# A change to a kernel

A Trainium2 kernel in Tile for eight cores. Each change is traced through the code before it is run; then its result is given, and at the end why.

## The inputs

From the reference program:

~~~python
D_MODEL = 2048
BATCH = 1
SEQ = 512
DEPTH = 1
HEAD_DIM = 128
ROPE_THETA = 10000.0
BLOCK = 128
A_PATTERNS = ((128, 1), (512, 4), (2048, 16))
A_HEADS_PER_GROUP = 4
A_GROUPS = len(A_PATTERNS)
A_HEADS = A_HEADS_PER_GROUP * A_GROUPS
A_QKV = A_HEADS * HEAD_DIM
A_OUT = A_HEADS_PER_GROUP * HEAD_DIM
B_Q_HEADS = 8
B_KV_HEADS = 2
B_GROUP = B_Q_HEADS // B_KV_HEADS
B_WINDOW = 128
B_Q = B_Q_HEADS * HEAD_DIM
B_KV = B_KV_HEADS * HEAD_DIM
IN_COLS = 3 * A_QKV + B_Q + 2 * B_KV + 2 * D_MODEL
PEER_HEADS = 8
PEER_QDIM = 256
PEER_HALF = PEER_QDIM // 2
N_KEYS = 128
N_EXPERTS = N_KEYS * N_KEYS
PEER_TOPK = 16
PEER_CHUNK = 128
PLE_DIM = 256
LN_EPS = 1e-5
DN_ALPHA = (2 * DEPTH) ** 0.25
DN_BETA = (8 * DEPTH) ** -0.25
kernel_name = "hybrid_dilated_swa_peer_deepnorm"
_drawn_inputs = setup_float32
def setup_float32(seed: int = 0) -> dict:
    key = jax.random.key(0)
    ks = jax.random.split(key, 18)
    f = jnp.float32
    def nrm(k, shape, scale):
        return jax.random.normal(k, shape, f) * scale
    return {
        "x": nrm(ks[0], (BATCH, SEQ, D_MODEL), 1.0),
        "p": nrm(ks[1], (DEPTH, BATCH, SEQ, PLE_DIM), 1.0),
        "w_in": nrm(ks[2], (DEPTH, D_MODEL, IN_COLS), D_MODEL ** -0.5),
        "sinks": nrm(ks[3], (DEPTH, B_Q_HEADS), 0.5),
        "w_branch_a": nrm(ks[4], (DEPTH, A_OUT, D_MODEL), A_OUT ** -0.5),
        "w_branch_b": nrm(ks[5], (DEPTH, B_Q, D_MODEL), B_Q ** -0.5),
        "w_out": nrm(ks[6], (DEPTH, D_MODEL, D_MODEL), DN_BETA * D_MODEL ** -0.5),
        "ln1_g": 1.0 + nrm(ks[7], (DEPTH, D_MODEL), 0.02),
        "ln1_b": nrm(ks[8], (DEPTH, D_MODEL), 0.02),
        "peer_wq": nrm(ks[9], (DEPTH, D_MODEL, PEER_HEADS * PEER_QDIM), D_MODEL ** -0.5),
        "peer_subkeys": nrm(ks[10], (DEPTH, PEER_HEADS, 2, N_KEYS, PEER_HALF), PEER_HALF ** -0.5),
        "peer_u": nrm(ks[11], (DEPTH, N_EXPERTS, D_MODEL), D_MODEL ** -0.5),
        "peer_v": nrm(ks[12], (DEPTH, N_EXPERTS, D_MODEL), DN_BETA * PEER_HEADS ** -0.5),
        "ple_gate": nrm(ks[13], (DEPTH, D_MODEL, D_MODEL), D_MODEL ** -0.5),
        "ple_proj": nrm(ks[14], (DEPTH, PLE_DIM, D_MODEL), DN_BETA * PLE_DIM ** -0.5),
        "ln2_g": 1.0 + nrm(ks[15], (DEPTH, D_MODEL), 0.02),
        "ln2_b": nrm(ks[16], (DEPTH, D_MODEL), 0.02),
    }
def setup_float32(seed=0):
    import zlib
    import numpy as np
    out = dict(_drawn_inputs(seed))
    spreads = {}
    factors = {'sinks': 8.0, 'ln2_g': 2.748, 'ln2_b': 2.901}
    for name, (base, spread) in spreads.items():
        noise = np.random.default_rng([zlib.crc32(name.encode()), seed]).standard_normal(out[name].shape)
        drawn = base * np.exp(spread * noise) if base else spread * noise
        out[name] = __import__('jax').numpy.asarray(drawn.astype(out[name].dtype))
    for name, factor in factors.items():
        out[name] = (out[name] * factor).astype(out[name].dtype)
    return out
def setup_inputs():
    return {k: jnp.asarray(v).astype(jnp.bfloat16) for k, v in setup_float32(0).items()}
~~~

## The kernel

This version passes the check below. Parts that the changes do not touch are left out, as marked.

~~~python
import numpy as np
import concourse.bass as bass
import concourse.tile as tile
from concourse import mybir
from concourse.kernels.custom_comms import mesh
BF = mybir.dt.bfloat16
F32 = mybir.dt.float32
U32 = mybir.dt.uint32
ALU = mybir.AluOpType
ACTF = mybir.ActivationFunctionType
AX = mybir.AxisListType
RG = [list(range(8))]
ALPHA = float(2.0 ** 0.25)
SCALE = float(128.0 ** -0.5)
# ... lines 15 to 51 left out
    ident = np.eye(128, dtype=np.float32)
    swap = np.roll(ident, 64, axis=0)
    ones = np.full((128, 128), 1.0 / 2048, np.float32)
    iota = np.tile(np.arange(128, dtype=np.float32)[None, :], (128, 1))
# ... lines 56 to 59 left out
def kernel(tc, ins, outs):
# ... lines 61 to 71 left out
    pid = nc.partition_id()
    par = pid % 2
    slot = pid // 2
    kvh = pid // 4
    x_d = ins["x"][0]
    w_d = ins["w_in"][0]
    with ExitStack() as es:
        cst = es.enter_context(tc.tile_pool(name="cst", bufs=1))
        blk = es.enter_context(tc.tile_pool(name="blk", bufs=22))
        b8 = es.enter_context(tc.tile_pool(name="b8", bufs=6))
        wk = es.enter_context(tc.tile_pool(name="wk", bufs=2))
        dr = es.enter_context(tc.tile_pool(name="dr", bufs=1, space=bass.MemoryType.DRAM))
        ps = es.enter_context(tc.tile_pool(name="ps", bufs=2, space=bass.MemoryType.PSUM))
        flip = [0]
        def evac(out, in_, scale=None, act=False):
            flip[0] += 1
            if act or flip[0] % 2:
                if scale is None:
                    nc.scalar.copy(out, in_)
                else:
                    nc.scalar.mul(out, in_, scale)
            else:
                if scale is None:
                    nc.vector.tensor_copy(out, in_)
                else:
                    nc.vector.tensor_scalar(out, in_, scale, None, ALU.mult)
        def mm():
            return ps.tile([128, 512], F32, name="mm", tag="mm", bufs=4)
        def aux():
            return ps.tile([128, 512], F32, name="aux", tag="aux", bufs=2)
        def auxt():
            return ps.tile([128, 8, 128], BF, name="auxt", tag="aux", bufs=2)
        def utr():
            return ps.tile([128, 8, 128], BF, name="utr", tag="utr", bufs=2)
        def b4(shape, dt, name):
            return blk.tile(shape, dt, name=name, tag="blk")
        def t8(shape, dt, name):
            return b8.tile(shape, dt, name=name, tag="b8")
        def sm2(shape, dt, name):
            return wk.tile(shape, dt, name=name, tag="t2", bufs=6)
# ... lines 112 to 117 left out
        def ag(out, in_):
            mesh.tile_mesh_allgather_device(tc, out, in_, "R p f -> S p R f", replica_groups=RG, stream=stream())
        with tc.manual_schedule(engines={mybir.EngineType.PE}):
            clock = [0.0]
            later = []
            def after(delay, cost, fn):
                later.append((clock[0] + delay, len(later), cost, fn))
            def due(limit):
                while True:
                    ready = [e for e in later if e is not None and e[0] <= limit]
                    if not ready:
                        return
                    e = min(ready, key=lambda z: (z[0], z[1]))
                    later[e[1]] = None
                    clock[0] = max(clock[0], e[0]) + e[2]
                    e[3]()
            def pe(cost, fn, arrive=0.0):
                due(max(clock[0], arrive))
                clock[0] = max(clock[0], arrive)
                fn()
                clock[0] += cost
            fillers = []
            def hold(dst, src):
                nc.vector.tensor_copy(dst, src)
            def fill():
                while any(e is not None for e in later):
                    nxt = min(e[0] for e in later if e is not None)
                    if nxt <= clock[0] or not fillers:
                        due(max(nxt, clock[0]))
                    else:
# ... lines 148 to 165 stand in the diff
                for h in range(2):
                    t = b4([128, 8, 256], BF, "wpair")
                    if src is not None:
                        hold(t[0:1, 0, 0:1], src)
                    nc.sync.dma_start(out=t[:], in_=v[:, h * 8:(h + 1) * 8, :])
# ... lines 171 to 187 stand in the diff
            nc.sync.dma_start(out=snk_b[:], in_=ins["sinks"][0:1, :].to_broadcast([128, 1]))
# ... lines 189 to 196 stand in the diff
                for h in range(2):
                    t = utr() if h else auxt()
                    for k in range(8):
# ... lines 200 to 213 stand in the diff
            hT = [None, None]
# ... lines 215 to 237 stand in the diff
            sel = cst.tile([8, 128], BF, name="sel")
# ... lines 239 to 246 stand in the diff
            nc.sync.dma_start(out=wbb[:], in_=ins["w_branch_b"][0].rearrange("(k p) c -> p k c", p=128))
            for k in range(2):
# ... lines 249 to 280 stand in the diff
                return ap.rearrange("p (a b m) -> p a b m", a=2, b=4)
            def roped(src, tab, dst, in_blocks):
                n, w = src.shape[1], src.shape[2]
                a = wk.tile([128, 2, 768], BF, name="ra", tag="ra")
# ... lines 285 to 287 left out
                def second():
# ... lines 289 to 303 left out
            tab_t, tab_o, tab_ox = rp[:, :, 0:512], rp[:, :, 512:768], rp[:, :, 512:1024]
            qB = cst.tile([128, 512], BF, name="qB")
# ... lines 306 to 311 left out
            vA1 = cst.tile([128, 2, 128], BF, name="vA1")
            vA2 = cst.tile([128, 2, 128], BF, name="vA2")
            zf = zrn[:].rearrange("p r t -> p (r t)")
            def consume_a():
# ... lines 316 to 331 stand in the diff
                v_ = sm2([128, 512], BF, "v_")
                vz = sm2([128, 512], BF, "vz")
                nc.vector.tensor_copy(vz[:], zf[:, bass.ds(3072 + kvh * 512, 512)])
                nc.vector.tensor_copy(blocks(v_[:]), halves(vz[:]))
                after(2.5, 0.3, lambda: tokens_major(v_[:], 4, vB))
# ... lines 337 to 342 stand in the diff
                n = len(pieces)
                w = n * 128
                sm = wk.tile([128, 896], F32, name="sm", tag="w4", bufs=3)
                mx = wk.tile([128, 5], F32, name="mx", tag="mx", bufs=6)
                for c0 in range(0, n, 4):
                    s = mm()
                    m1 = min(n, c0 + 4)
# ... lines 350 to 362 left out
                def second():
# ... lines 364 to 398 left out
            def attend_b(b):
                pcs = [(nat(qB, b), nat(kB, kb), vB[:, kb, :]) for kb in ((b - 1, b) if b else (0,))]
                attend("b", pcs, mb[:, (0 if b else 128):256], snk[:, 0:1], ob_v[:, :, b * 64:(b + 1) * 64],
                       done_b)
            def attend_a(u):
                sl = slice(u * 128, (u + 1) * 128)
                pcs = [(qAt[:, sl], nat(kA0, kb), vA0[:, kb, :]) for kb in ((1, 2, 3) if u else (0, 1))]
                for g in (1, 2):
                    for kb in range(u + 1):
                        qo, ko = g * 256, (g - 1) * 256
# ... lines 409 to 451 stand in the diff
                nc.scalar.copy(skT[:], t[:, 0:2, :])
            def p_table():
                t = utr()
                for tb in range(4):
                    for h in range(2):
                        nc.tensor.transpose(t[:, h * 4 + tb, :], pr[:, tb, h * 128:(h + 1) * 128], ident)
                for c in range(2):
# ... lines 459 to 471 stand in the diff
                    for c in range(16):
# ... lines 473 to 480 stand in the diff
                    nc.vector.tensor_tensor(y, y, mv[:, 2:3, :].to_broadcast(shp), ALU.subtract)
                    nc.vector.tensor_tensor(y, y, lnp[:, gi, :].unsqueeze(2).to_broadcast(shp), ALU.mult)
                    nc.vector.reciprocal(mv[:, 1, :], mv[:, 1, :])
# ... lines 484 to 493 stand in the diff
                for i in range(8):
                    nc.tensor.matmul(y[:, 256:512], wbr[1][:, i, c * 128:(c + 1) * 128],
                                     orB[:, i, :].rearrange("p (r t) -> p r t", r=8)[:, :, hs], start=i == 0, stop=i == 7)
                for j in range(4):
# ... lines 498 to 513 stand in the diff
                for r in range(8):
                    nc.tensor.matmul(q[:], ident, mr[:, r, :], start=r == 0, stop=r == 7)
                y = h1f[:, :, hs]
                nc.vector.scalar_tensor_tensor(y, xm[:, :, hs], ALPHA, q[:].rearrange("p (c t) -> p c t", c=16), ALU.mult, ALU.add)
                h1s = wk.tile([128, 16, 32], BF, name="h1s", tag="h1s", bufs=1)
# ... lines 519 to 527 stand in the diff
            ti = cst.tile([128, 4, 2, 16], U32, name="ti")
            bv = cst.tile([128, 4, 16], F32, name="bv")
            bi = cst.tile([128, 4, 16], U32, name="bi")
            gs = cst.tile([128, 4, 2], F32, name="gs")
# ... lines 532 to 534 left out
            gr = [None, None]
            def top16(vals, idx, src, scratch):
                nc.vector.max(vals[:, 0:8], src)
                nc.vector.max_index(idx[:, 0:8], vals[:, 0:8], src)
# ... lines 539 to 552 stand in the diff
                    q = aux()
                    for c in range(2):
                        nc.tensor.matmul(q[:, c * 128:(c + 1) * 128], qT[:, c, tl * 128:(tl + 1) * 128], skT[:, c, :], start=True, stop=True)
# ... lines 556 to 567 left out
                hb = slice(2 * h, 2 * h + 2)
# ... lines 569 to 603 left out
            def one_hot(h, t0, kr, gsd):
                oh = wk.tile([128, 2, 128, 8], BF, name="oh", tag="w4", bufs=3)
                for c in range(2):
                    nc.vector.tensor_tensor(oh[:, c], kr[:, c:c + 1, t0:t0 + 8].to_broadcast([128, 128, 8]), iota8, ALU.is_equal)
                nc.vector.tensor_tensor(oh[:, 0], oh[:, 0], kr[:, 2:3, t0:t0 + 8].to_broadcast([128, 128, 8]), ALU.mult)
# ... lines 609 to 615 stand in the diff
                evac(act=True, out=gsd[:].rearrange("p s l t -> p (s l) t")[:, :, a:a + 4], in_=q[:].rearrange("p (t i) -> p i t", t=4))
                if a == 28:
                    g = t8([128, 8, 16, 32], BF, "gr")
# ... lines 619 to 622 left out
            def embed(c, pls):
# ... lines 624 to 634 left out
                for h in range(2):
                    hc = slice(h * 256, (h + 1) * 256)
                    nc.vector.scalar_tensor_tensor(pls[h][:, :, c, :], th[:, hc].rearrange("p (s t) -> p s t", s=8), 1.0,
                                                   r[:, hc].rearrange("p (s t) -> p s t", s=8), ALU.add, ALU.mult)
# ... lines 639 to 696 stand in the diff
                if ec < 16:
                    t = b4([128, 2048], BF, "vt")
                    nc.sync.dma_start(out=t[:], in_=ins["peer_v"][0][ec * 128:(ec + 1) * 128, :])
                    vt.append(t)
            def row_tables():
                q = aux()
# ... lines 703 to 743 stand in the diff
                return outs[0][0].rearrange("(r4 t a) d -> a r4 t d", r4=4, t=64, a=2)[a][:, b * 16:(b + 1) * 16, :]
            def v_part(b, c4, snd):
                q = mm()
# ... lines 747 to 753 left out
            def finish_block(b, rcv):
# ... lines 755 to 764 left out
                def stats():
                    m = aux()
                    nc.tensor.matmul(m[:, 0:2], tok[:], st2[:], start=True, stop=True)
                    mv = wk.tile([128, 4], F32, name="mv2", tag="mv2")
# ... lines 769 to 793 left out
~~~

## The check

Each version is built for the chip and then run in the instruction-level simulator with its race detector on. The run must end, and the outputs must be finite and agree with the reference within bounds. A version can fail by a data race, a semaphore race, a deadlock, NaN or inf, wrong values, a read of memory that it has not written, or a refusal by the build. The simulator fills memory that was never written with NaN and refuses most reads of bytes that still belong to an earlier tile. Tile gives a tile its slot at its first write; tiles of one tag take their slots in the order in which the code first writes them, while other ready work may be reordered; a deadlock over slots is found when the kernel is built. The race detector takes semaphore waits and drains, with what follows from them, as order. Queue order serves between TensorE's matmuls and transposes, except in the row-tile case below; on another engine it does not order a compute instruction's write after an earlier compute instruction's read, whatever the distance. It also counts as data races, when nothing orders them, two engines on one PSUM bank and 32-partition quadrant, reads included; two matmuls from different row tiles of one tiling mode into one bank and quadrant; and two Pool instructions in which different Q7 cores both read or both write the same 16 partitions, the cores being counted from each operand's start partition. A wait on an engine's compute instruction covers its earlier compute instructions. Most reads of SBUF or PSUM bytes last written under another tensor's name are refused, padding included.

## Change 1, to the kernel above

~~~diff
--- before.py
+++ after.py
@@ -148,18 +148,40 @@
                         cost, fn = fillers.pop(0)
                         fn()
                         clock[0] += cost
+            def pairs(ap):
+                return ap.bitcast(F32)
             cc = cst.tile([128, 512], BF, name="cc")
             nc.scalar.dma_start(out=cc[:], in_=c_d[:, :])
             ident, swap, ones, iota = (cc[:, i * 128:(i + 1) * 128] for i in range(4))
-            xr = []
+            xr, wqd = [], []
+            v = w_d[:, bass.ds(pid * 512, 512)].rearrange("(k p) c -> p k c", p=128)
+            def load_quad(h):
+                t = b4([128, 4, 512], BF, "wqd")
+                nc.sync.dma_start(out=t[:], in_=v[:, h * 4:(h + 1) * 4, :])
+                wqd.append(t)
             for tb in range(4):
                 t = b4([128, 2048], BF, "xr")
                 nc.sync.dma_start(out=t[:], in_=x_d[tb * 128:(tb + 1) * 128, :])
                 xr.append(t)
+                if tb == 0:
+                    load_quad(0)
+            load_quad(1)
+            load_quad(2)
             def load_mat(col):
                 t = b4([128, 16, 128], BF, "wm")
                 nc.sync.dma_start(out=t[:], in_=w_d[:, bass.ds(col, 128)].rearrange("(k p) c -> p k c", p=128))
                 return t
+            def load_rows(dram, src=None):
+                res = []
+                v = dram.rearrange("(a c i s) n -> a i c s n", a=4, c=8, s=2)
+                for h in range(2):
+                    t = b4([128, 8, 256], BF, "wrows")
+                    if src is not None:
+                        hold(t[0:1, 0, 0:1], src)
+                    for a in range(4):
+                        nc.sync.dma_start(out=t[a * 32:(a + 1) * 32].rearrange("p (c s) n -> p c s n", s=2), in_=v[a][:, h * 4:(h + 1) * 4])
+                    res.append(t)
+                return lambda k, c: res[k // 8][:, k % 8, c * 128:(c + 1) * 128]
             def load_pair(dram, src=None):
                 res = []
                 v = dram.rearrange("(k p) c -> p k c", p=128)
@@ -171,17 +193,12 @@
                     res.append(t)
                 return lambda k, c: res[k // 8][:, k % 8, c * 128:(c + 1) * 128]
             w_sn = load_mat(4096 + pid * 128 + kvh * 1024)
+            load_quad(3)
             rp = b4([128, 2, 1024], BF, "rp")
             nc.sync.dma_start(out=rp[:, :, 0:512], in_=rope_d[:, :, :].rearrange("a p t -> p a t"))
             nc.sync.dma_start(out=rp[:, :, 512:768], in_=rope_d[:, :, bass.ds(par * 256, 256)].rearrange("a p t -> p a t"))
             nc.sync.dma_start(out=rp[:, :, 768:1024], in_=rope_d[:, :, bass.ds(256 - par * 256, 256)].rearrange("a p t -> p a t"))
             w_qB = load_mat(4608 + pid * 128)
-            wqd = []
-            v = w_d[:, bass.ds(pid * 512, 512)].rearrange("(k p) c -> p k c", p=128)
-            for h in range(4):
-                t = b4([128, 4, 512], BF, "wqd")
-                nc.sync.dma_start(out=t[:], in_=v[:, h * 4:(h + 1) * 4, :])
-                wqd.append(t)
             mb = cst.tile([128, 256], BF, name="mb")
             nc.sync.dma_start(out=mb[:], in_=mb_d[:, :])
             snk_b = cst.tile([128, 1], BF, name="snk_b")
@@ -189,8 +206,10 @@
             ma = b4([128, 1408], BF, "ma")
             nc.sync.dma_start(out=ma[:], in_=ma_d[bass.ds(par, 1), :, :].rearrange("a p t -> p (a t)"))
             snk = cst.tile([128, 2], F32, name="snk")
-            nc.vector.tensor_scalar(snk[:, 0:1], snk_b[:], 1.0 / SCALE, None, ALU.mult)
-            nc.vector.tensor_copy(snk[:, 1:2], snk_b[:])
+            xo = b4([128, 2, 512], BF, "xo")
+            xv = x_d.rearrange("(q b j e) (a f) -> q e a j b f", q=4, b=2, e=2, a=4)
+            for a in range(4):
+                nc.sync.dma_start(out=xo[a * 32:(a + 1) * 32], in_=xv[bass.ds(pid % 4, 1), bass.ds(kvh, 1), a].rearrange("q e j b f -> (q e j) b f"))
             gw = [load_pair(w_d[:, bass.ds(6144 + n * 2048 + pid * 256, 256)]) for n in range(2)]
             xT = [t8([128, 8, 512], BF, "xT") for _ in range(2)]
             def x_block(tb):
@@ -200,14 +219,6 @@
                         nc.tensor.transpose(t[:, k, :], xr[tb][:, (h * 8 + k) * 128:(h * 8 + k + 1) * 128], ident)
                     ov = xT[h][:].rearrange("p k (a m) -> p k a m", a=2)[:, :, :, tb * 64:(tb + 1) * 64]
                     evac(ov, t[:].rearrange("p k (m a) -> p k a m", a=2))
-            for tb in range(4):
-                pe(1.1, lambda tb=tb: x_block(tb), 4.5 + 1.7 * tb)
-            xm = cst.tile([128, 16, 64], BF, name="xm")
-            for h in range(2):
-                nc.vector.tensor_copy(xm[:, h * 8:(h + 1) * 8, :], xT[h][:, :, bass.ds(pid * 64, 64)])
-            iot = cst.tile([128, 128, 8], BF, name="iot")
-            nc.vector.tensor_copy(iot[:], iota.unsqueeze(2).to_broadcast([128, 128, 8]))
-            iota8 = iot[:]
             def xall(k):
                 return xT[k // 8][:, k % 8, :]
             uts, urs, wqs = [], [], []
@@ -215,23 +226,26 @@
             def u_fetch(src=None):
                 if len(urs) < 16:
                     ec = len(urs)
-                    ur = b4([128, 2048], BF, "ur")
+                    ur = b4([128, 4, 512], BF, "ur")
                     if src is not None:
-                        hold(ur[0:1, 0:1], src)
-                    nc.sync.dma_start(out=ur[:], in_=ins["peer_u"][0][ec * 128:(ec + 1) * 128, :])
+                        hold(ur[0:1, 0, 0:1], src)
+                    v = ins["peer_u"][0][ec * 128:(ec + 1) * 128, :].rearrange("(b j) (a f) -> a j b f", b=4, a=4)
+                    for a in range(4):
+                        nc.sync.dma_start(out=ur[a * 32:(a + 1) * 32], in_=v[a])
                     urs.append(ur)
-            def u_load(act=False):
+            def u_load():
                 ec = len(uts)
-                ut = b4([128, 16, 128], BF, "ut")
+                ut = b4([128, 8, 128, 2], BF, "ut")
                 uts.append(ut)
-                for h in range(2):
-                    t = utr()
-                    for k in range(8):
-                        nc.tensor.transpose(t[:, k, :], urs[ec][:, (h * 8 + k) * 128:(h * 8 + k + 1) * 128], ident)
-                    evac(ut[:, h * 8:(h + 1) * 8, :], t[:], act=act or hT[0] is not None)
+                nc.vector.transpose(pairs(ut[:].rearrange("p c e s -> p (c e s)")).rearrange("p (c b j) -> p c b j", c=8, b=4),
+                                    pairs(urs[ec][:].rearrange("p b f -> p (b f)")).rearrange("p (b c i) -> p c b i", b=4, c=8))
                 u_fetch()
             wo = []
-            lnr = cst.tile([64, 128], BF, name="lnr")
+            lnt = b4([128, 512], BF, "lnt")
+            nc.gpsimd.memset(lnt[:], 0.0)
+            for n, nm in enumerate(("ln1_g", "ln1_b")):
+                for a in range(4):
+                    nc.sync.dma_start(out=lnt[a * 32 + n:a * 32 + n + 1, :], in_=ins[nm][0:1, a * 512:(a + 1) * 512])
             lng = cst.tile([8, 2, 256], BF, name="lng")
             for n, nm in enumerate(("ln2_g", "ln2_b")):
                 nc.sync.dma_start(out=lng[:, n, :], in_=ins[nm][0].rearrange("(d f) -> d f", d=8))
@@ -239,8 +253,6 @@
             nc.sync.dma_start(out=sel[:], in_=sel_d[:, :])
             tok = cst.tile([128, 128], F32, name="tok")
             nc.sync.dma_start(out=tok[:], in_=tok_d[:, :])
-            for n, nm in enumerate(("ln1_g", "ln1_b", "ln2_g", "ln2_b")):
-                nc.sync.dma_start(out=lnr[n * 16:(n + 1) * 16, :], in_=ins[nm][0].rearrange("(c p) -> c p", p=128))
             wba = b4([128, 4, 256], BF, "wba")
             nc.sync.dma_start(out=wba[:], in_=ins["w_branch_a"][0].rearrange("(k p) c -> p k c", p=128))
             wbb = b4([128, 8, 256], BF, "wbb")
@@ -249,32 +261,56 @@
                 t = b4([128, 2048], BF, "wo")
                 nc.sync.dma_start(out=t[:], in_=ins["w_out"][0][k * 128:(k + 1) * 128, :])
                 wo.append(t)
+            wop = []
+            def permute_wo():
+                for k in range(2):
+                    t = b4([128, 16, 128], BF, "wop")
+                    for e in range(2):
+                        nc.gpsimd.tensor_scalar(t[:].rearrange("p (c s) (a i) -> p s c a i", s=2, a=4)[:, e],
+                                                wo[k][:].rearrange("p (a c i s) -> p s c a i", a=4, c=8, s=2)[:, e], 0.5, None, ALU.mult)
+                    wop.append(t)
             wbr = [wba, wbb]
             zs = t8([128, 8, 512], BF, "zs")
             zr = t8([128, 8, 512], BF, "zr")
             zsn = sm2([128, 512], BF, "zsn")
             zrn = t8([128, 8, 512], BF, "zrn")
             quads = {}
+            def quad_cols(t, tb):
+                return t.rearrange("p (a b m) -> p b a m", a=2, b=4)[:, tb]
+            def quad_first(tb):
+                for j in range(4):
+                    if tb == 0:
+                        quads[j] = mm()
+                    for k in range(4):
+                        nc.tensor.matmul(quad_cols(quads[j][:], tb), wqd[0][:, k, j * 128:(j + 1) * 128], quad_cols(xall(k), tb), start=tb == 0 and k == 0, stop=False)
             def quad(j, part):
-                if part == 0:
-                    quads[j] = mm()
                 q = quads[j]
                 for k in range(part * 4, part * 4 + 4):
-                    nc.tensor.matmul(q[:], wqd[k // 4][:, k % 4, j * 128:(j + 1) * 128], xall(k), start=k == 0, stop=k == 15)
+                    nc.tensor.matmul(q[:], wqd[k // 4][:, k % 4, j * 128:(j + 1) * 128], xall(k), start=False, stop=k == 15)
                 if part < 3:
                     return
                 nc.scalar.copy(zs[:, 2 * j, :], q[:])
                 nc.vector.tensor_copy(zs[:, 2 * j + 1, 0:256], q[:, 256:512])
                 nc.vector.tensor_copy(zs[:, 2 * j + 1, 256:512], q[:, 0:256])
-            def single(w, dst):
-                q = mm()
-                for k in range(16):
-                    nc.tensor.matmul(q[:], w[:, k, :], xall(k), start=k == 0, stop=k == 15)
-                nc.scalar.copy(dst, q[:])
+            def single(w, dst, q):
+                def part(p):
+                    for k in range(p * 4, p * 4 + 4):
+                        nc.tensor.matmul(q[:], w[:, k, :], xall(k), start=k == 0, stop=k == 15)
+                    if p == 3:
+                        nc.scalar.copy(dst, q[:])
+                for p in range(4):
+                    pe(1.05, lambda: part(p))
             zq = cst.tile([128, 512], BF, name="zq")
-            pe(4.2, lambda: single(w_sn, zsn[:]), 13.0)
-            ag(zrn[:], zsn[:])
-            pe(4.2, lambda: single(w_qB, zq[:]), 17.2)
+            pe(1.1, lambda: x_block(0), 4.5)
+            for tb in range(1, 4):
+                pe(1.1, lambda: x_block(tb), 4.5 + 1.7 * tb)
+                pe(1.1, lambda: quad_first(tb - 1), 6.5)
+            pe(1.1, lambda: quad_first(3), 12.5)
+            def quad_parts(part):
+                for j in range(4):
+                    pe(1.05, lambda: quad(j, part))
+            quad_parts(1)
+            quad_parts(2)
             def blocks(ap):
                 return ap.rearrange("p (b a m) -> p a b m", b=4, a=2)
             def halves(ap):
@@ -316,16 +352,16 @@
                 roped(zr[:, 3:4, :], tab_ox, kA0[:], True)
                 roped(zr[:, 0:3, 0:256], tab_o, qAt[:], False)
                 roped(zr[:, 4:6, 0:256], tab_o, kA12[:], False)
-                for _ in range(4):
-                    u_fetch(zr[0:1, 0, 0:1])
-                wqs.append(load_pair(ins["peer_wq"][0], zr[0:1, 0, 0:1]))
+                u_fetch(zr[0:1, 0, 0:1])
+                wqs.append(load_rows(ins["peer_wq"][0], zr[0:1, 0, 0:1]))
                 u_fetch(zr[0:1, 0, 0:1])
                 v_ = sm2([128, 512], BF, "v_")
                 nc.vector.tensor_copy(blocks(v_[:]), halves(zr[:, 6, :]))
                 after(1.5, 0.3, lambda: tokens_major(v_[:], 4, vA0))
                 after(0.5, 0.15, lambda: tokens_major(zr[:, 7, 0:256], 2, vA1))
+                permute_wo()
+                join("a")
             def consume_b():
-                roped(zq[:].unsqueeze(1), tab_t, qB[:], True)
                 kz = sm2([128, 512], BF, "kz")
                 nc.vector.tensor_copy(kz[:], zf[:, bass.ds(2048 + kvh * 512, 512)])
                 roped(kz[:].unsqueeze(1), tab_t, kB[:], True)
@@ -337,6 +373,10 @@
                 v2 = sm2([128, 256], BF, "v2")
                 nc.vector.tensor_copy(v2[:], zf[:, bass.ds(pid * 256, 256)])
                 after(2.5, 0.15, lambda: tokens_major(v2[:], 2, vA2))
+                join("b")
+            def consume_q():
+                roped(zq[:].unsqueeze(1), tab_t, qB[:], True)
+                join("q")
             def nat(t, b):
                 return t[:, b * 128:(b + 1) * 128]
             def attend(kind, pieces, mask, init, dst, done=None):
@@ -409,43 +449,69 @@
                         pcs.append((qAt[:, qo + u * 128:qo + (u + 1) * 128], kA12[:, ko + kb * 128:ko + (kb + 1) * 128], (vA1 if g == 1 else vA2)[:, kb, :]))
                 attend("a", pcs, ma[:, 512:1408] if u else ma[:, 0:512], -3e38, osA[:, sl],
                        done_a)
-            after(5.5, 0.0, consume_b)
-            for b in range(4):
-                after(10.0 + 2.2 * b, 0.3, lambda b=b: attend_b(b))
-            for j in range(4):
-                for part in range(4):
-                    pe(1.05, lambda j=j, part=part: quad(j, part))
+            joined = []
+            def join(kind):
+                joined.append(kind)
+                if "a" in joined and "b" in joined and len(joined) == 2 or kind != "q" and len(joined) == 3:
+                    after(2.6, 0.4, lambda: attend_a(1))
+                    after(3.4, 0.4, lambda: attend_a(0))
+                if len(joined) == 3:
+                    for b in range(4):
+                        after(4.0 + 1.2 * b, 0.3, lambda b=b: attend_b(b))
+            single(w_sn, zsn[:], aux())
+            ag(zrn[:], zsn[:])
+            after(4.6, 0.0, consume_b)
+            quad_parts(3)
             a2a(zr[:], zs[:])
-            after(4.2, 0.0, consume_a)
-            after(7.0, 0.4, lambda: attend_a(1))
-            after(8.2, 0.4, lambda: attend_a(0))
-            sg = b4([128, 4, 512], BF, "sg")
-            def gate(n, c):
-                q = mm()
+            after(4.4, 0.0, consume_a)
+            single(w_qB, zq[:], mm())
+            after(0.8, 0.0, consume_q)
+            nc.vector.tensor_scalar(snk[:, 0:1], snk_b[:], 1.0 / SCALE, None, ALU.mult)
+            nc.vector.tensor_copy(snk[:, 1:2], snk_b[:])
+            iot = cst.tile([128, 128, 8], BF, name="iot")
+            nc.vector.tensor_copy(iot[:], iota.unsqueeze(2).to_broadcast([128, 128, 8]))
+            iota8 = iot[:]
+            sg = b4([128, 4, 2, 256], BF, "sg")
+            def gate(h, n, c):
                 st = [0]
+                q = []
                 def part():
-                    for k in range(st[0], st[0] + 4):
-                        nc.tensor.matmul(q[:], gw[n](k, c), xall(k), start=k == 0, stop=k == 15)
-                    st[0] += 4
+                    if st[0] == 0:
+                        q.append(mm())
+                    for k in range(st[0], st[0] + 8):
+                        nc.tensor.matmul(q[0][:, 0:256], gw[n](k, c), xall(k).rearrange("p (r t) -> p r t", r=8)[:, :, h * 32:(h + 1) * 32], start=k == 0, stop=k == 15)
+                    st[0] += 8
                     if st[0] == 16:
-                        nc.scalar.activation(sg[:, n * 2 + c, :], q[:], ACTF.Tanh, scale=0.5)
+                        nc.scalar.activation(sg[:, n * 2 + c, h, :], q[0][:, 0:256], ACTF.Tanh, scale=0.5)
                 return part
-            for n in range(2):
-                for c in range(2):
-                    part = gate(n, c)
-                    for _ in range(4):
-                        pe(1.05, part)
+            for h in range(2):
+                for n in range(2):
+                    for c in range(2):
+                        part = gate(h, n, c)
+                        for _ in range(2):
+                            if h == 0:
+                                pe(1.05, part)
+                                if n == 1 and c == 1 or clock[0] > 1e9:
+                                    u_load()
+                            else:
+                                fillers.append((1.05, part))
             sk = wk.tile([128, 2, 128], BF, name="sk", tag="m1")
             nc.sync.dma_start(out=sk[:], in_=ins["peer_subkeys"][0][0].rearrange("c n d -> n c d"))
             pr = wk.tile([128, 4, 256], BF, name="pr", tag="w4", bufs=3)
             nc.sync.dma_start(out=pr[:], in_=ins["p"][0][0].rearrange("(b t) c -> t b c", t=128))
-            lnp = cst.tile([128, 4, 16], F32, name="lnp")
             skT = cst.tile([128, 2, 128], BF, name="skT")
             pT = cst.tile([128, 2, 512], BF, name="pT")
+            xm = cst.tile([128, 16, 64], BF, name="xm")
+            lnp = cst.tile([128, 2, 16], F32, name="lnp")
             def tables():
-                t = utr()
-                nc.tensor.transpose(t[:, 0, 0:64], lnr[:], ident[0:64, 0:64])
-                nc.vector.tensor_copy(lnp[:], t[:, 0, 0:64].rearrange("p (n c) -> p n c", n=4))
+                xf = wk.tile([128, 8, 64, 2], BF, name="xf", tag="ra")
+                nc.vector.transpose(pairs(xf[:].rearrange("p c t s -> p (c t s)")).rearrange("p (c b j) -> p c b j", c=8, b=2),
+                                    pairs(xo[:].rearrange("p b f -> p (b f)")).rearrange("p (b c i) -> p c b i", b=2, c=8))
+                nc.scalar.copy(xm[:].rearrange("p (c s) t -> p c s t", s=2), xf[:].rearrange("p c t s -> p c s t"))
+                lnf = wk.tile([128, 8, 32, 2], BF, name="lnf", tag="mg")
+                nc.vector.transpose(pairs(lnf[:].rearrange("p c j s -> p (c j s)")).rearrange("p (c j) -> p c j", c=8),
+                                    pairs(lnt[:]).rearrange("p (c i) -> p c i", c=8))
+                nc.vector.tensor_copy(lnp[:].rearrange("p n (c s) -> p n c s", s=2), lnf[:, :, 0:2, :].rearrange("p c n s -> p n c s"))
                 t = utr()
                 for c in range(2):
                     nc.tensor.transpose(t[:, c, :], sk[:, c, :], ident)
@@ -459,13 +525,13 @@
                     for a in range(2):
                         nc.vector.tensor_copy(pT[:, c, :].rearrange("p (h a r t) -> p a r h t", h=2, a=2, r=4)[:, a],
                                               t[:, c * 4:(c + 1) * 4, :].rearrange("p r (h t a) -> p a r h t", h=2, a=2)[:, a])
-            fillers.append((0.3, tables))
+            fillers.append((0.15, tables))
             fillers.append((0.6, p_table))
-            for _ in range(12):
-                fillers.append((1.9, u_load))
-            def layer_norm(y, n, gi, dst, cont, wait=0.0):
+            def layer_norm(y, n, gi, dst, cont, then=None):
                 cat = wk.tile([128, 16, 2, n], BF, name="cat", tag="cat", bufs=1)
                 nc.vector.tensor_copy(cat[:, :, 0, :], y)
+                warm = wk.tile([128, 1], F32, name="warm", tag="warm")
+                nc.scalar.activation(warm[:], y[:, 0, 0:1], ACTF.Sqrt, scale=0.0)
                 nc.scalar.activation(cat[:, :, 1, :], y, ACTF.Square)
                 def stats():
                     st = aux()
@@ -473,8 +539,8 @@
                         nc.tensor.matmul(st[:, 0:2 * n], ones, cat[:, c, :, :], start=c == 0, stop=c == 15)
                     mu, e2 = st[:, 0:n], st[:, n:2 * n]
                     mv = wk.tile([128, 3, n], F32, name="mv", tag="mv")
-                    nc.scalar.activation(mv[:, 0, :], mu, ACTF.Square)
                     nc.vector.tensor_copy(mv[:, 2, :], mu)
+                    nc.vector.tensor_tensor(mv[:, 0, :], mv[:, 2, :], mv[:, 2, :], ALU.mult)
                     nc.vector.scalar_tensor_tensor(mv[:, 1, :], e2, 1e-5, mv[:, 0, :], ALU.add, ALU.subtract)
                     nc.scalar.activation(mv[:, 1, :], mv[:, 1, :], ACTF.Sqrt)
                     shp = [128, 16, n]
@@ -484,10 +550,11 @@
                     nc.vector.tensor_tensor(y, y, mv[:, 1:2, :].to_broadcast(shp), ALU.mult)
                     nc.vector.tensor_tensor(dst, y, lnp[:, gi + 1, :].unsqueeze(2).to_broadcast(shp), ALU.add)
                     after(1.5 + 0.08 * n, 0.0, cont)
-                after(wait + 0.5 + 0.04 * n, 0.55, stats)
+                    if then is not None:
+                        after(0.2, 0.3, then)
+                after(0.5 + 0.04 * n, 0.55, stats)
             h1f = cst.tile([128, 16, 64], F32, name="h1f")
             oA = orA[:].rearrange("p (j a) (r t) -> p j (a r) t", j=4, r=4)
-            sgv = sg[:].rearrange("p n (r t) -> p n r t", r=8)
             def branch(h, c, mg):
                 hs = slice(h * 32, (h + 1) * 32)
                 y = mm()
@@ -498,16 +565,15 @@
                     nc.tensor.matmul(y[:, 0:256], wbr[0][:, j, c * 128:(c + 1) * 128], oA[:, j, :, hs], start=j == 0, stop=j == 3)
                 m1 = wk.tile([128, 2, 256], BF, name="m1", tag="m1")
                 for a in range(2):
-                    nc.vector.scalar_tensor_tensor(m1[:, a, :].rearrange("p (r t) -> p r t", r=8), sgv[:, a * 2 + c, :, hs], 1.0,
-                                                   y[:, a * 256:(a + 1) * 256].rearrange("p (r t) -> p r t", r=8), ALU.add, ALU.mult)
+                    nc.vector.scalar_tensor_tensor(m1[:, a, :], sg[:, a * 2 + c, h, :], 1.0, y[:, a * 256:(a + 1) * 256], ALU.add, ALU.mult)
                 nc.vector.tensor_tensor(mg[:, c, :], m1[:, 0, :], m1[:, 1, :], ALU.add)
             def w_out_part(c2, mg, ms):
                 q = mm()
                 for ci in range(2):
                     c = c2 * 2 + ci
                     for k in range(2):
-                        nc.tensor.matmul(q[:, ci * 256:(ci + 1) * 256], wo[k][:, c * 128:(c + 1) * 128], mg[:, k, :], start=k == 0, stop=k == 1)
-                evac(ms[:, :, c2 * 2:c2 * 2 + 2, :], q[:].rearrange("p (c s t) -> p s c t", c=2, s=8), 0.5)
+                        nc.tensor.matmul(q[:, ci * 256:(ci + 1) * 256], wop[k][:, c, :], mg[:, k, :], start=k == 0, stop=k == 1)
+                evac(ms[:, :, c2 * 2:c2 * 2 + 2, :], q[:].rearrange("p (c s t) -> p s c t", c=2, s=8), act=True)
             def mixed(h, mr):
                 hs = slice(h * 32, (h + 1) * 32)
                 q = aux()
@@ -519,9 +585,9 @@
                 def cont():
                     hT[h] = t8([128, 8, 512], BF, "hT")
                     ag(hT[h][:], h1s[:].rearrange("p c t -> p (c t)"))
-                    nc.vector.tensor_tensor(y, y, lnp[:, 1, :].unsqueeze(2).to_broadcast([128, 16, 32]), ALU.add)
+                    nc.gpsimd.tensor_tensor(y, y, lnp[:, 1, :].unsqueeze(2).to_broadcast([128, 16, 32]), ALU.add)
                     after(5.2, 4.2, lambda: queries(h))
-                layer_norm(y, 32, 0, h1s[:], cont)
+                layer_norm(y, 32, 0, h1s[:], cont, waiting[0] if h == 1 else None)
             def hk(h, k):
                 return hT[h][:, :, k * 32:(k + 1) * 32]
             tv = cst.tile([128, 4, 2, 16], F32, name="tv")
@@ -539,14 +605,20 @@
                 nc.vector.match_replace(scratch, vals[:, 0:8], src, -3e38)
                 nc.vector.max(vals[:, 8:16], scratch)
                 nc.vector.max_index(idx[:, 8:16], vals[:, 8:16], scratch)
+            seen = [False, False]
+            waiting = []
             def queries(h):
+                seen[h] = True
                 qT = sm2([128, 2, 256], BF, "qT")
                 q = mm()
                 for c in range(2):
                     for k in range(16):
                         nc.tensor.matmul(q[:, c * 256:(c + 1) * 256], wqs[0](k, c), hk(h, k), start=k == 0, stop=k == 15)
                 nc.scalar.copy(qT[:], q[:].rearrange("p (c t) -> p c t", c=2))
-                after(4.2 + 1.0, 0.3, lambda: scores(h, qT))
+                if h == 0:
+                    waiting.append(lambda: scores(h, qT))
+                else:
+                    after(4.2 + 1.0, 0.3, lambda: scores(h, qT))
             def scores(h, qT):
                 for tl in range(2):
                     tb = h * 2 + tl
@@ -609,7 +681,7 @@
                 for e in range(2):
                     after(2.2 + 1.3 * e, 0.27, lambda e=e: products(h, t0, e, oh, gsd))
             def products(h, t0, e, oh, gsd):
-                q = aux()
+                q = aux() if e else ps.tile([128, 512], F32, name="utq", tag="utr", bufs=2)
                 for i in range(4):
                     nc.tensor.matmul(q[:, i * 128:(i + 1) * 128], oh[:, 1, :, e * 4 + i], oh[:, 0, :, e * 4 + i], start=True, stop=True)
                 a = t0 + e * 4
@@ -639,58 +711,47 @@
             def embed_add(h, pls):
                 plr = sm2([128, 8, 64], BF, "plr")
                 a2a(plr[:], pls[h][:].rearrange("p s c t -> p s (c t)"))
-                v = h1f[:, :, h * 32:(h + 1) * 32]
-                nc.vector.scalar_tensor_tensor(v, v, 2.0 * ALPHA, plr[:].rearrange("p s (c t) -> p (s c) t", c=2), ALU.mult, ALU.add)
+                nc.scalar.mul(hbp[:, :, h * 32:(h + 1) * 32], plr[:].rearrange("p s (c t) -> p (s c) t", c=2), 0.5)
             on_gate = [[], []]
             gls = []
             def weigh(h, ec, gl):
                 gv = gl[:, h * 256:(h + 1) * 256].rearrange("p (b r t) -> p b r t", b=2, r=8)
                 nc.vector.tensor_tensor(gv, gv, gr[h][:, :, ec, :].rearrange("p r (b t) -> p b r t", b=2), ALU.mult)
-            banks = {}
             def expert(ec, h):
-                if h == 0:
-                    banks[ec] = mm()
-                q = banks[ec]
+                q = mm()
                 for k in range(16):
-                    nc.tensor.matmul(q[:, h * 256:(h + 1) * 256], uts[ec][:, k, :], hk(h, k).rearrange("p r (b t) -> p b r t", b=2), start=k == 0, stop=k == 15)
-                if h == 0:
-                    return
-                if ec % 4 == 0:
+                    nc.tensor.matmul(q[:, 0:256], uts[ec][:, k // 2, :, k % 2], hk(h, k).rearrange("p r (b t) -> p b r t", b=2), start=k == 0, stop=k == 15)
+                if ec // 4 == len(gls):
                     gls.append(b4([128, 4, 512], BF, "gl"))
-                gl = gls[-1][:, ec % 4, :]
-                nc.scalar.activation(gl, q[:], ACTF.Gelu)
-                for h in range(2):
-                    if gr[h] is None:
-                        on_gate[h].append(lambda h=h: weigh(h, ec, gl))
-                    else:
-                        weigh(h, ec, gl)
+                gl = gls[ec // 4][:, ec % 4, :]
+                nc.scalar.activation(gl[:, h * 256:(h + 1) * 256], q[:, 0:256], ACTF.Gelu)
+                if gr[h] is None:
+                    on_gate[h].append(lambda: weigh(h, ec, gl))
+                else:
+                    weigh(h, ec, gl)
+            fill()
             for h in range(2):
                 mg = wk.tile([128, 2, 256], BF, name="mg", tag="mg")
                 ms = t8([128, 8, 16, 32], BF, "ms")
                 mr = t8([128, 8, 512], BF, "mr")
-                if h == 0:
-                    fill()
+                while fillers and h == 1:
+                    cost, fn = fillers.pop(0)
+                    pe(cost, fn)
                 for c in range(2):
                     pe(1.6, lambda c=c: branch(h, c, mg))
-                if h == 0:
-                    pe(0.3, lambda: None)
+                if h == 0 and fillers:
+                    cost, fn = fillers.pop(0)
+                    pe(cost, fn)
                 for c2 in range(8):
                     pe(0.55, lambda c2=c2: w_out_part(c2, mg, ms))
                 a2a(mr[:], ms[:].rearrange("p s c t -> p s (c t)"))
-                after(5.2, 2.1, lambda h=h, mr=mr: mixed(h, mr))
+                for _ in range(2):
+                    u_load()
+                after(5.2 if h == 0 else 8.0, 2.1, lambda h=h, mr=mr: mixed(h, mr))
             pj = cst.tile([128, 2, 256], BF, name="pj")
             nc.sync.dma_start(out=pj[:], in_=ins["ple_proj"][0].rearrange("(k p) c -> p k c", p=128))
-            while hT[1] is None:
-                nxt = min(e[0] for e in later if e is not None)
-                if fillers and nxt > clock[0]:
-                    cost, fn = fillers.pop(0)
-                    fn()
-                    clock[0] += cost
-                else:
-                    due(max(nxt, clock[0]))
-            fillers.clear()
+            hbp = wk.tile([128, 16, 64], BF, name="hbp", tag="ra")
             pls = [wk.tile([128, 8, 2, 32], BF, name="pls", tag="m1") for _ in range(2)]
-            due(clock[0] + 5.0)
             vt = []
             def v_fetch():
                 ec = len(vt)
@@ -703,41 +764,60 @@
                 nc.tensor.matmul(q[:], sel[:], lng[:].rearrange("d n f -> d (n f)"), start=True, stop=True)
                 nc.scalar.copy(gb, q[:])
                 hb = wk.tile([128, 16, 64], BF, name="hb", tag="ra")
-                nc.scalar.mul(hb[:, 0:8, :], h1f[:, 0:8, :], 0.5)
-                nc.vector.tensor_scalar(hb[:, 8:16, :], h1f[:, 8:16, :], 0.5, None, ALU.mult)
+                nc.scalar.mul(hb[:], h1f[:], ALPHA)
                 hrow = b8.tile([64, 2048], BF, name="hrow", tag="b8")
                 def second():
                     for h in range(2):
                         t = utr()
                         for c in range(8):
+                            nc.tensor.transpose(t[0:64, c, :], hbp[:, h * 8 + c, :], ident)
+                        evac(act=True, out=hrow[:, h * 1024:(h + 1) * 1024], in_=t[0:64, :, :].rearrange("p c d -> p (c d)"))
+                    hv = hrow[:].rearrange("t (a c i s) -> t s c a i", a=4, c=8, s=2)
+                    for h in range(2):
+                        t = utr()
+                        for c in range(8):
                             nc.tensor.transpose(t[0:64, c, :], hb[:, h * 8 + c, :], ident)
-                        evac(hrow[:, h * 1024:(h + 1) * 1024], t[0:64, :, :].rearrange("p c d -> p (c d)"))
+                        for e in range(2):
+                            ov = hv[:, e, h * 4:(h + 1) * 4]
+                            nc.vector.tensor_tensor(ov, ov, t[0:64].rearrange("t (c s) (a i) -> t s c a i", s=2, a=4)[:, e], ALU.add)
                     bounce = dr.tile([64, 2048], BF, name="bounce")
                     nc.sync.dma_start(out=bounce[:, :], in_=hrow[:])
                     for d in range(8):
                         nc.sync.dma_start(out=base[d * 16:(d + 1) * 16, :, :],
                                           in_=bounce[:, d * 256:(d + 1) * 256].rearrange("(b t) f -> t b f", t=16))
-                after(2.0, 1.1, second)
+                after(2.0, 2.2, second)
             late = t8([128, 6, 256], BF, "late")
             base, gb = late[:, 0:4, :], late[:, 4:6, :].rearrange("p n f -> p (n f)")
-            for ec in range(16):
-                if len(uts) < 16:
-                    pe(1.1, lambda: u_load(True))
-                else:
-                    room = 22 - (16 - ec) - (ec // 4 + 1) - (2 if 4 <= ec <= 11 else 0)
+            def next_due():
+                ts = [e[0] for e in later if e is not None]
+                return min(ts) if ts else None
+            n = [0, 0]
+            asked = [False, False]
+            pg = None
+            while n[1] < 16:
+                while len(uts) < min(16, n[0] + 4):
+                    u_load()
+                if len(uts) == 16:
+                    room = 22 - (16 - n[1]) - len(gls) - (2 if pg is not None and n[1] < 12 else 0)
                     while len(vt) < min(room, 16):
                         v_fetch()
-                for h in range(2):
-                    pe(2.1, lambda: expert(ec, h))
-                if ec == 4:
-                    pg = load_pair(ins["ple_gate"][0])
-                if ec in (9, 10):
-                    pe(4.8, lambda c=ec - 9: embed(c, pls))
-                    if ec == 10:
-                        for h in range(2):
-                            embed_add(h, pls)
-                if ec == 14:
-                    pe(0.3, row_tables)
+                if n[1] == 4 and pg is None:
+                    pg = load_rows(ins["ple_gate"][0])
+                if seen[0] and n[0] < 16 and (n[0] <= n[1] or (not seen[1] and n[0] < 8)):
+                    pe(2.1, lambda: expert(n[0], 0))
+                    n[0] += 1
+                elif seen[1]:
+                    pe(2.1, lambda: expert(n[1], 1))
+                    n[1] += 1
+                    if n[1] in (10, 11):
+                        pe(4.8, lambda c=n[1] - 10: embed(c, pls))
+                        if n[1] == 11:
+                            for h in range(2):
+                                embed_add(h, pls)
+                    if n[1] == 14:
+                        pe(0.3, row_tables)
+                else:
+                    due(max(next_due(), clock[0]))
             while len(vt) < 16:
                 v_fetch()
             def rows(b, a):
~~~

### Trace

1. Hunks in order.
- `pairs` added; `wqd` loads move up; `load_rows` added.
- `snk` writes move; `xo` load added (tag `blk`); x blocks now interleave with projections.
- `u_fetch`/`u_load` use DVE transposes; `lnr` becomes `lnt` (`blk`).
- `wop` added (Pool, `blk`); `quad_first` splits the quad accumulation over column blocks; `single` takes its bank.
- Consumers get `join`; gates run per token half, the second half as fillers.
- `tables` builds `xm` and `lnp`, with `xf` on `ra` and `lnf` on `mg`; `layer_norm` gains `warm` and `then`.
- `queries` defers `scores(0)`; `products` uses `utr` alternately; experts run per half in their own `mm` bank.
- `hbp` (`ra`), a two-part `hrow`, and a new expert loop.

2. `quad_first`: columns for `tb` are [a=2, m=64], 128 of 512. The flag is `start=tb == 0 and k == 0`. Does a single start serve four column blocks? The Trainium skill's PSUM page says the first matmul clears the bits of the whole 2 KiB bank, and a later matmul without the flag overwrites where the bit is clear. So tb=0,k=0 clears; tb=1,k=0 overwrites its clear columns; tb=3,k=3 adds. `quad(j, 1)` then adds k=4..7 everywhere. Rows k=0..15 are each counted once. Four `mm` banks stay open; `single(w_sn, zsn[:], aux())` uses another tag, and `mm()` for `w_qB` follows `quad_parts(3)`, so bank 0 is evacuated by then.

3. `load_quad` reads outer `v`. Is it rebound before `load_quad(3)`? `load_rows` and `load_pair` have their own local `v`; the outer one stands.

4. Feature order. `ur` puts d = a*512+f on partition a*32+j, expert b*32+j. As fp32 pairs, f = c*64+i*2+s. A 32x32 transpose gives partition a*32+i, free (c, b j, s). `uts[ec][:, k // 2, :, k % 2]` therefore has k = 2c+s. `load_rows` splits rows as `(a c i s)`, giving the same k. `wop` permutes w_out columns to `(c s) (a i)`, so the mixed outputs match; the 0.5 moved from `evac` into `wop`. fp32 here is only carriage of two bf16 values; the high half being finite, no pair is a NaN pattern.

5. `xm`: the old slice was columns pid*64, parity pid//4, block pid%4. The new view has row q*128+b*64+j*2+e with q=pid%4, e=`kvh`, so m=b*32+j. Same tokens. `lnt` is memset whole before rows a*32+n arrive, so the transpose reads no unwritten byte; `lnf[:, :, 0:2, :]` picks gain and bias. `lnp` now has two rows, and `gi` is 0 in the one printed call.

6. `join`: order a,b then q schedules `attend_a` at length 2 and not again, because `kind != "q"` fails. Orders with q earlier schedule at length 3. `attend_b` is scheduled once. `snk` is written right after `after(0.8, 0.0, consume_q)`, before any `attend_b` can run. The delay of `roped`'s `second` is in lines left out.

7. Does `mixed(0)` read `xm` before `tables` is emitted? Ten fillers are queued: eight gate halves, then `tables` and `p_table`. `fill()` drains some while attention finishes, one goes after `branch`, and the rest run before h=1's branches, with `mixed(0)` due 5.2 after the a2a. If `fill()` takes three, six remain: four gate parts, 4.2, so `tables` starts before 5.2. If it took only one or two, `mixed` would come first. The number depends on attention delays left out; this stays open.

8. `waiting[0]` in `mixed(1)`: `queries(0)` falls at about 5.2+2.1+1.78+0.55+4.06+5.2 = 18.9 after the first a2a. `mixed(1)` falls at about 3.2+4.4+2.1+0.55+8.0 = 18.25 plus the filler time. A couple of fillers put queries first. The 8.0 delay serves that, with a modest margin.

9. `blk` has 22 slots. Initial tiles: xr 4, wqd 4, wm 2, rp, ma, xo, gw 4, lnt, wba, wbb, wo 2 = 22. `consume_a` needs ur, two wrows and ur, then two wop: the four xr and four wqd slots serve. `sg` and the first two `u_load` calls take five more: 11 in all, against 11 from xr, wqd, wm and rp, plus wo 2 after `permute_wo`. `urs[0]` and `urs[1]` exist because `consume_a` fetched twice.

10. Late room: `22 - (16 - n[1]) - len(gls)` omits the next `gl`. At n=[12,12]: four uts, three gl, 15 vt = 22, and `expert(12, 0)` wants a fourth gl. Does that lock? Its activation waits, but `expert(12, 1)` writes a different `mm` bank of four and needs no gl to run on PE. It then frees uts[12], and gl is next in tag order. No cycle.

11. `b8`: xT now lives into the fillers. With orA and orB counted under this tag, branch(0) sees xT 2, orA, orB, ms, mr = 6, which fits; where orA and orB are allocated is left out. The fillers end before ms of h=1 is written.

12. `hrow`: hbp is in natural order and written first; then `ov` adds `hb` through `t s c a i`, [64,4,4,32] on both sides. One input is SBUF, one PSUM. The sum ALPHA*h1+0.5*plr equals the old half of 2*ALPHA*h1+plr. `hbp` and `hb` use the two `ra` slots.

13. `products` on `utr`: 512 fp32 is 2 KiB, the same bank size. The Pool add on `y` and the `wop` scaling touch SBUF only, starting at partition 0. `next_due()` is called only while `queries(1)` is pending, so it is not None.

14. No certain fault appears. The riskiest new access is `mixed(0)` reading `xm` and `lnp`, closed by `while fillers and h == 1:` if enough fillers ran earlier. The permutation is consistent throughout, and the bank clearing is right. A pass is expected, the remaining doubt being emission order and b8 slots.

Verdict before the run: it passes the check (chance of passing: 70 in 100).

### Result

The version passed the check.

## Why change 1 passed

A near version deadlocked:

~~~text
concourse.bass_interp.DeadlockException: Deadlock detected!
Tile mm_391 (needed by I-392, InstMatmult from kernel.py::299) is waiting for a slot of tag 'mm' (without tag= or offset=, a tile's tag is its name) of pool 'ps' (bufs=4); all of that tag's slots are held by mm_238, mm_243, mm_248, mm_253.
If the tiles on a line above must be live at the same time, raise bufs= for their tag or give some of them another tag.
Core 0, ins I-393, InstMatmult from kernel.py::299 deadlocked waiting for instruction I-392, InstMatmult from kernel.py::299 to start in instruction I-393
[cut]
~~~

From that version to this one (the hunks that bear on the fault; 14 others are left out):

~~~diff
--- before.py
+++ after.py
@@ -293,6 +293,5 @@
                 nc.vector.tensor_copy(zs[:, 2 * j + 1, 0:256], q[:, 256:512])
                 nc.vector.tensor_copy(zs[:, 2 * j + 1, 256:512], q[:, 0:256])
-            def single(w, dst):
-                q = mm()
+            def single(w, dst, q):
                 def part(p):
                     for k in range(p * 4, p * 4 + 4):
@@ -452,16 +453,18 @@
             def join(kind):
                 joined.append(kind)
-                if len(joined) == 2:
-                    after(3.0, 0.4, lambda: attend_a(1))
-                    after(4.2, 0.4, lambda: attend_a(0))
+                if "a" in joined and "b" in joined and len(joined) == 2 or kind != "q" and len(joined) == 3:
+                    after(2.6, 0.4, lambda: attend_a(1))
+                    after(3.4, 0.4, lambda: attend_a(0))
+                if len(joined) == 3:
                     for b in range(4):
-                        after(5.0 + 2.2 * b, 0.3, lambda b=b: attend_b(b))
-            single(w_sn, zsn[:])
+                        after(4.0 + 1.2 * b, 0.3, lambda b=b: attend_b(b))
+            single(w_sn, zsn[:], aux())
             ag(zrn[:], zsn[:])
-            after(8.4, 0.0, consume_b)
+            after(4.6, 0.0, consume_b)
             quad_parts(3)
             a2a(zr[:], zs[:])
             after(4.4, 0.0, consume_a)
-            single(w_qB, zq[:])
+            single(w_qB, zq[:], mm())
+            after(0.8, 0.0, consume_q)
             nc.vector.tensor_scalar(snk[:, 0:1], snk_b[:], 1.0 / SCALE, None, ALU.mult)
             nc.vector.tensor_copy(snk[:, 1:2], snk_b[:])
~~~

The count comes from the code and the message: `mm()` draws from tag `mm` with `bufs=4`. A slot frees only after its tile's last access, here a read.

`quad_first(0)` takes all four with `quads[j] = mm()` for j = 0 to 3. Those sums stay open through `quad_parts(1)` and `quad_parts(2)`. Their readers, such as `nc.scalar.copy(zs[:, 2 * j, :], q[:])`, are reached only past `if part < 3:`, that is, in `quad_parts(3)`. `w_sn` is projected before that, so the kernel now writes `single(w_sn, zsn[:], aux())`, which takes a bank of another tag. `single(w_qB, zq[:], mm())` may use `mm` because it follows `quad_parts(3)`.

The near version had `q = mm()` inside `single` and called `single(w_sn, zsn[:])` at the same place: a fifth `mm` tile. PE stands under `manual_schedule`, so its matmuls wait for that slot, ahead of the `quad(j, 3)` matmuls that would free one. The message reports `mm_391` waiting with all slots held by `mm_238`, `mm_243`, `mm_248`, `mm_253`. It does not name the Python tiles, but it places the waiting matmul at line 299, which by the hunk header `-293,6` is the matmul of `single` in the near version, and the first call of `single` is the one for `w_sn`. The four holders are numbered five apart, which fits one `mm()` and four matmuls for each `j` in `quad_first(0)`.

The change of that one bank alone was not run; other lines differ too.

On a chip. No chip run of this version is shown, and a pass in the simulator leaves that open.

The trace in hindsight. Step 2 decided it: "Four `mm` banks stay open; `single(w_sn, zsn[:], aux())` uses another tag", with the `w_qB` bank taken after `quad_parts(3)`. That is the point where the near version stopped, though step 14 named another access as the riskiest.



Steps 7, 8 and 11 rested on lines left out: how many fillers `fill()` takes, the margin of `waiting[0]`, and where `orA` and `orB` are allocated. The pass settles all three for this build: `tables` precedes `mixed(0)`, `queries(0)` precedes `mixed(1)`, and the `b8` slots suffice.

To carry over. When accumulations are split so that several PSUM tiles stay open, count the open tiles of the tag against its `bufs` at each new allocation in the fixed PE order, and check that the instructions that free one do not come later in that order.
